# A change to a kernel

A Trainium2 kernel in Tile. Each change is traced through the code before it is run; then its result is given, and at the end why.

## The inputs

From the reference program:

~~~python
D_MODEL = 1024
BATCH = 1
SEQ = 256
DEPTH = 2
HEAD_DIM = 64
A_HEADS = 4
A_KEY_DIM = 64
A_VAL_DIM = 64
A_CHUNK = 16
B_CHANNELS = 256
B_KERNEL = 31
C_HEADS = 4
C_PATTERNS = ((128, 1), (512, 4), (2048, 16))
C_BLOCK = 64
D_HEADS = 4
D_KV_HEADS = 2
D_HALF_WINDOW = 128
ROPE_THETA = 500000.0
ROPE_DIM = HEAD_DIM // 4
FFN_DIM = 2816
N_EXPERTS = 8
TOP_K = 2
EXPERT_DIM = 3584
MOE_BLOCK = 128
A_WIDTH = A_HEADS * A_VAL_DIM
B_WIDTH = B_CHANNELS
C_WIDTH = C_HEADS * HEAD_DIM
D_WIDTH = D_HEADS * HEAD_DIM
MIX_WIDTH = A_WIDTH + B_WIDTH + C_WIDTH + D_WIDTH
IN_SIZES = (A_HEADS * A_KEY_DIM, A_HEADS * A_KEY_DIM, A_HEADS * A_KEY_DIM, A_WIDTH, A_WIDTH,
            B_CHANNELS, B_CHANNELS,
            C_WIDTH, C_WIDTH, C_WIDTH,
            D_WIDTH, D_KV_HEADS * HEAD_DIM, D_KV_HEADS * HEAD_DIM)
IN_WIDTH = sum(IN_SIZES)
DEEPNORM_ALPHA = (2 * DEPTH) ** 0.25
DEEPNORM_BETA = (8 * DEPTH) ** -0.25
LN_EPS = 1e-5
RMS_EPS = 1e-6
NEG_INF = -1e30
def setup_inputs(seed: int = 0) -> dict:
    key = jax.random.key(seed)
    ks = jax.random.split(key, 24)
    nrm = lambda k, shape, scale: jax.random.normal(k, shape, jnp.float32) * scale
    n_dense = (DEPTH + 1) // 2
    n_moe = DEPTH // 2
    return {
        "x": nrm(ks[0], (BATCH, SEQ, D_MODEL), 1.0),
        "c": nrm(ks[1], (BATCH, D_MODEL), 1.0),
        "positions": jnp.broadcast_to(jnp.arange(SEQ, dtype=jnp.int32), (BATCH, SEQ)),
        "w_ada": nrm(ks[2], (DEPTH, D_MODEL, 6 * D_MODEL), 0.1 * D_MODEL ** -0.5),
        "b_ada": nrm(ks[3], (DEPTH, 6 * D_MODEL), 0.01),
        "w_in": nrm(ks[4], (DEPTH, D_MODEL, IN_WIDTH), D_MODEL ** -0.5),
        "w_out": nrm(ks[5], (DEPTH, MIX_WIDTH, D_MODEL), DEEPNORM_BETA * MIX_WIDTH ** -0.5),
        "a_lower_bound": nrm(ks[6], (DEPTH, A_HEADS * A_KEY_DIM), 0.5),
        "a_norm_w": 1.0 + nrm(ks[7], (DEPTH, A_VAL_DIM), 0.02),
        "b_conv_w": nrm(ks[8], (DEPTH, B_KERNEL, B_CHANNELS), B_KERNEL ** -0.5),
        "b_conv_b": nrm(ks[9], (DEPTH, B_CHANNELS), 0.02),
        "b_norm_w": 1.0 + nrm(ks[10], (DEPTH, B_CHANNELS), 0.02),
        "b_norm_b": nrm(ks[11], (DEPTH, B_CHANNELS), 0.02),
        "d_sink": nrm(ks[12], (DEPTH, D_HEADS), 1.0),
        "ln_w": 1.0 + nrm(ks[13], (DEPTH, 2, D_MODEL), 0.02),
        "ln_b": nrm(ks[14], (DEPTH, 2, D_MODEL), 0.02),
        "ffn_w_up": nrm(ks[15], (n_dense, D_MODEL, 2 * FFN_DIM), D_MODEL ** -0.5),
        "ffn_w_down": nrm(ks[16], (n_dense, FFN_DIM, D_MODEL), DEEPNORM_BETA * FFN_DIM ** -0.5),
        "moe_router": nrm(ks[17], (n_moe, D_MODEL, N_EXPERTS), D_MODEL ** -0.5),
        "moe_w_up": nrm(ks[18], (n_moe, N_EXPERTS, D_MODEL, 2 * EXPERT_DIM), D_MODEL ** -0.5),
        "moe_w_down": nrm(ks[19], (n_moe, N_EXPERTS, EXPERT_DIM, D_MODEL), DEEPNORM_BETA * EXPERT_DIM ** -0.5),
    }
def setup_inputs(seed=0):
    import zlib
    import numpy as np
    out = dict(_drawn_inputs(seed))
    spreads = {}
    factors = {'b_ada': 3.317,
     'a_lower_bound': 4.691,
     'a_norm_w': 23.037,
     'b_conv_b': 4.759,
     'b_norm_w': 23.973,
     'b_norm_b': 8.0,
     'd_sink': 70.593}
    for name, (base, spread) in spreads.items():
        noise = np.random.default_rng([zlib.crc32(name.encode()), seed]).standard_normal(out[name].shape)
        drawn = base * np.exp(spread * noise) if base else spread * noise
        out[name] = __import__('jax').numpy.asarray(drawn.astype(out[name].dtype))
    for name, factor in factors.items():
        out[name] = (out[name] * factor).astype(out[name].dtype)
    return out
~~~

## The kernel

This version passes the check below. Parts that the changes do not touch are left out, as marked.

~~~python
import math
from contextlib import ExitStack
import numpy as np
import concourse.bass as bass
from concourse import mybir
F32 = mybir.dt.float32
F32R = mybir.dt.float32r
I32 = mybir.dt.int32
U32 = mybir.dt.uint32
U8 = mybir.dt.uint8
AF = mybir.ActivationFunctionType
ALU = mybir.AluOpType
AX = mybir.AxisListType
P = 128
S = 256
NB = S // P
D = 1024
KD = D // P
DEPTH = 2
NH = 4
HD = 64
CONV = 31
PAD = CONV // 2
ROPE = 16
HR = ROPE // 2
THETA = 500000.0
FFN = 2816
NE = 8
EDIM = 3584
FB = 256
NFB = FFN // FB
NEB = EDIM // FB
ALPHA = (2 * DEPTH) ** 0.25
LN_EPS = 1e-5
RMS_EPS = 1e-6
NEG = -1e30
RING = 10
RAW = 4
AHEAD = 1
PAIRS = 5
PROJ = (1, 0)
MIX = (6, 3)
FEED = (2, 2, 2, 3, 3, 3, 3, 3, 3, 3, 0)
PACKED = 4 * P + HR
SMALL = 5 * P + HR + HD
LEVELS = (1, 2, 4, 8, 16, 32)
def shape_constants():
    t = np.arange(S)
    d = np.abs(t[:, None] - t[None, :])
    mult = (d <= 64).astype(np.int64) + (t[:, None] % 4 == t[None, :] % 4) + (t[:, None] % 16 == t[None, :] % 16)
    with np.errstate(divide="ignore"):
        bias_c = np.where(mult > 0, 8.0 * np.log(np.maximum(mult, 1)), 8.0 * NEG).astype(np.float32)
    bias_d = np.where(d <= 128, 0.0, 8.0 * NEG).astype(np.float32)
    bias = np.stack([bias_c, bias_d]).reshape(2, NB, P, S).transpose(2, 0, 1, 3)
    s, u = np.meshgrid(np.arange(P), np.arange(P), indexing="ij")
    masks = []
    for h in LEVELS:
        same = (s // (2 * h)) == (u // (2 * h))
        masks.append(same & (s // h % 2 != u // h % 2))
    masks.append(s == u)
    masks = np.stack(masks, axis=1).astype(np.float32)
    inv = (np.float64(THETA) ** (-np.arange(HR) * (2.0 / ROPE))).astype(np.float32)
    small = np.zeros((P, SMALL), np.float32)
    small[:, 0:P] = np.eye(P)
    small[:, P:2 * P] = s < u
    small[:, 2 * P:3 * P] = 1.0
# ... lines 67 to 71 left out
    return {
        "k_bias": np.ascontiguousarray(bias),
        "k_masks": np.ascontiguousarray(masks),
        "k_small": small,
    }
def lay_out(i):
# ... lines 78 to 81 left out
    o["pos"] = n["positions"].reshape(NB, P).T
    o["w_ada"] = n["w_ada"].reshape(DEPTH, D, 6, KD, P).transpose(0, 2, 3, 4, 1).reshape(DEPTH, 6, KD // 2, 2, P, D).transpose(0, 1, 2, 4, 3, 5)
    o["b_ada_c"] = n["b_ada"].reshape(DEPTH, 6, KD, P).transpose(3, 0, 1, 2)
    cols = np.arange(3072)
    aq, aff, afb, ai, ag, bv, bg, cq, ck, cv = [cols[256 * j:256 * j + 256] for j in range(10)]
# ... lines 87 to 90 left out
    o["w_in"] = n["w_in"][:, :, order].reshape(DEPTH, 2, 4, P, 6, 512).transpose(0, 4, 1, 3, 2, 5)
    o["w_out"] = n["w_out"].reshape(DEPTH, 4, 2, P, D).transpose(0, 1, 3, 2, 4)
    lb = n["a_lower_bound"].reshape(DEPTH, NH, HD).transpose(2, 0, 1)
    o["lb"] = np.concatenate([lb, lb], axis=0)
    o["a_norm_w"] = n["a_norm_w"]
    cw = n["b_conv_w"].reshape(DEPTH, CONV, 2, P).transpose(3, 0, 2, 1)
    cb = [n[k].reshape(DEPTH, 2, P).transpose(2, 0, 1)[..., None] for k in ("b_conv_b", "b_norm_w", "b_norm_b")]
    o["conv"] = np.concatenate([cw] + cb, axis=3)
    o["sink"] = n["d_sink"].reshape(1, DEPTH * NH)
    ln = np.stack([n["ln_w"], n["ln_b"]], axis=2)
    o["ln"] = ln.reshape(DEPTH, 2, 2, D)
    o["ln_c"] = ln.reshape(DEPTH, 2, 2, KD, P).transpose(4, 0, 1, 2, 3)
    def up(w, nb):
        lead = w.shape[:-2]
        w = w.reshape(*lead, 2, 4, P, 2, nb, FB)
        k = len(lead)
        return w.transpose(*range(k), k + 4, k, k + 2, k + 1, k + 3, k + 5)
    o["f_up"] = up(n["ffn_w_up"][0], NFB)
    o["f_dn"] = n["ffn_w_down"][0].reshape(NFB, 2, P, D).transpose(0, 2, 1, 3)
    o["router"] = n["moe_router"][0].reshape(KD, P, NE).transpose(1, 0, 2)
    o["m_up"] = up(n["moe_w_up"][0], NEB)
    o["m_dn"] = n["moe_w_down"][0].reshape(NE, NEB, 2, P, D).transpose(0, 1, 3, 2, 4)
    o.update(shape_constants())
    return {k: np.ascontiguousarray(v) for k, v in o.items()}
OUTS = {"out": ((S, D), F32)}
def trunk(tc, a, dbg=None):
    nc = tc.nc
    ctx = ExitStack()
    V, A, T, G = nc.vector, nc.scalar, nc.tensor, nc.gpsimd
    const = ctx.enter_context(tc.tile_pool(name="const", bufs=1))
    base = ctx.enter_context(tc.tile_pool(name="base", bufs=1))
    sml = ctx.enter_context(tc.tile_pool(name="sml", bufs=2))
    psm = ctx.enter_context(tc.tile_pool(name="psm", bufs=1, space=bass.MemoryType.PSUM))
    psa = ctx.enter_context(tc.tile_pool(name="psa", bufs=2, space=bass.MemoryType.PSUM))
    def show(name, ap):
        if dbg is not None and name in dbg:
            nc.gpsimd.dma_start(a[name], ap)
    def bank(tag):
        return psm.tile([P, 512], F32, name=tag, bufs=count[tag])
    def acc2():
        return psa.tile([P, 2, 512], F32, name="acc")
    mix = ExitStack()
    work = mix.enter_context(tc.tile_pool(name="mix", bufs=1))
    count = {"pa": 2, "pb": 1, "pc": 1, "wp": 4, "hT": 4, "qS": 2, "FL": 2, "qk": 2, "qT": 2, "att": 2, "attT": 2,
             "aff": 2}
    def s4(name, tag, dt=F32):
        return work.tile([P, 1024], dt, name=name, tag=tag, bufs=count.get(tag, 1))
    def s2(name, tag):
        return work.tile([P, 512], F32, name=name, tag=tag, bufs=count.get(tag, 1))
    def s1(name, dt=F32):
        return base.tile([P, 256], dt, name=name, tag="k1", bufs=8)
    lo_, hi_ = slice(0, HD), slice(HD, P)
    sc = work.tile([P, D], F32, name="sc")
    nc.scalar.dma_start(sc, a["c"].to_broadcast([P, D]))
    small = const.tile([P, SMALL], F32, name="small")
    nc.scalar.dma_start(small, a["k_small"])
    ident, tri, ones = small[:, 0:P], small[:, P:2 * P], small[:, 2 * P:3 * P]
    slots, inv = small[:, 3 * P:4 * P], small[:, 4 * P:4 * P + HR]
    fold, place = small[:, PACKED:PACKED + HD], small[:, PACKED + HD:PACKED + HD + P]
    bac = const.tile([P, DEPTH, 6, KD], F32, name="bac")
    nc.scalar.dma_start(bac, a["b_ada_c"])
    x = const.tile([P, NB, D], F32, name="x")
    nc.scalar.dma_start(x, a["x"].rearrange("(b p) d -> p b d", p=P))
    lnc = const.tile([P, DEPTH, 2, 2, KD], F32, name="lnc")
    lbr = work.tile([P, DEPTH, NH], F32, name="lbr")
    mraw = s4("mraw", "FL")[:, 0:(len(LEVELS) + 1) * P].rearrange("p (m t) -> p m t", t=P)
    conv = work.tile([P, DEPTH, 2, CONV + 3], F32, name="conv")
    anw = work.tile([P, DEPTH, HD], F32, name="anw")
    pos = work.tile([P, NB], I32, name="pos")
    bias = work.tile([P, 2, NB, S], F32, name="bias")
    sink = const.tile([P, DEPTH * NH], F32, name="sink")
    rtr = const.tile([P, KD, NE], F32, name="rtr")
    def later_loads():
        for t, src in ((lnc, a["ln_c"]), (lbr, a["lb"]), (mraw, a["k_masks"]), (conv, a["conv"]), (pos, a["pos"]), (bias, a["k_bias"]),
                       (sink, a["sink"].to_broadcast([P, DEPTH * NH])), (rtr, a["router"])):
            nc.sync.dma_start(t, src)
        for l in range(DEPTH):
            nc.sync.dma_start(anw[:, l], a["a_norm_w"][l:l + 1, :].to_broadcast([P, HD]))
        V.tensor_copy(masks, mraw)
    def raw(name):
        return base.tile([P, 2048], F32, name=name, tag="raw", bufs=RAW)
    def split_w(src, name):
        w = raw(name)
        nc.sync.dma_start(w, src)
        return halves(w, name)
    def halves(w, name, at=None):
        out = []
        for j in range(2):
            wj = w[:, 1024 * j:1024 * j + 1024]
            if at is not None:
                pair = pairs[(2 * at + j) % PAIRS]
            else:
                pair = work.tile([P, 2, 1024], F32R, name=f"{name}{j}", tag="wp", bufs=count["wp"])
            split(pair[:, 0], pair[:, 1], wj)
            out.append((pair[:, 0], pair[:, 1]))
        return out
    def mm3(ps, xh, xl, wh, wl, first, last):
        T.matmul(ps, xh, wh, start=first, stop=False)
        T.matmul(ps, xh, wl, start=False, stop=False)
        T.matmul(ps, xl, wh, start=False, stop=last)
    def split(h, lo, src):
        A.copy(h, src)
        V.tensor_sub(lo, src, h.bitcast(F32))
    def rsqrt(v, eps, n):
        tile_ = lambda nm: s1(nm) if n == S else sml.tile([P, n], F32, name=nm, tag=f"{nm}{n}")
        ve, y, q = tile_("rs_v"), tile_("rs_y"), tile_("rs_q")
        V.tensor_scalar(ve, v, eps, None, op0=ALU.add)
        V.tensor_scalar(y.bitcast(U32), ve.bitcast(U32), 1, None, op0=ALU.logical_shift_right)
        V.tensor_scalar(y.bitcast(I32), y.bitcast(I32), -1.0, float(0x5F3759DF), op0=ALU.mult, op1=ALU.add)
        for _ in range(3):
            if n == 1:
                V.scalar_tensor_tensor(q, y, y[:, 0:1], ve, op0=ALU.mult, op1=ALU.mult)
            else:
                V.tensor_mul(q, y, y)
                V.tensor_mul(q, q, ve)
            V.tensor_scalar(q, q, -0.5, 1.5, op0=ALU.mult, op1=ALU.add)
            V.tensor_mul(y, y, q)
        return y
    def halves_T(name, tags=(("hT", "hT"), ("hT", "hT"))):
        return [[s4(f"{name}{q}{j}", tags[q][j], F32R).rearrange("p (k t) -> p k t", k=4) for j in range(2)] for q in range(2)]
    def affine(name, ps, q, cw, cb, n=P):
        t = s2(name, "aff")
        for j in range(4):
            k = 4 * q + j
            sl = slice(j * n, (j + 1) * n)
            if j % 2:
                A.activation(t[:, sl], ps[:, sl], AF.Identity, scale=cw[:, k:k + 1], bias=cb[:, k:k + 1])
            else:
                V.tensor_scalar(t[:, sl], ps[:, sl], cw[:, k:k + 1], cb[:, k:k + 1], op0=ALU.mult, op1=ALU.add)
        return t
    def transposed(src, b, q):
        ps = bank("pa")
        for j in range(4):
            k = 4 * q + j
            T.transpose(ps[:, j * P:(j + 1) * P], src[:, k * P:(k + 1) * P], ident)
        return ps
    def to_T(src, b, q, hT, cw, cb):
        t = affine("hTf", transposed(src, b, q), q, cw, cb)
        h, lo = [u[:, :, b * P:(b + 1) * P] for u in hT[q]]
        split(h, lo, t.rearrange("p (j t) -> p j t", j=4))
    A.activation(sc, sc, AF.Silu)
    mods = {}
    def ada_steps(todo):
        for l, piece in todo:
            c = mods[l, piece] = const.tile([P, KD], F32, name=f"mod{l}{piece}")
            for k in range(0, KD, 2):
                w = raw("wada")
                nc.sync.dma_start(w, a["w_ada"][l, piece, k // 2].rearrange("p j d -> p (j d)"))
                for i in range(2):
                    wi = w[:, D * i:D * i + D]
                    V.tensor_tensor_reduce(wi, wi, sc, 1.0, 0.0, ALU.mult, ALU.add, c[:, k + i:k + i + 1])
                if k == KD - 2:
                    V.scalar_tensor_tensor(c, c, float(piece in (1, 2, 4, 5)), bac[:, l, piece], op0=ALU.add, op1=ALU.add)
                yield
    ada = ada_steps([(0, 1), (0, 0), (0, 2), (0, 4), (0, 3), (0, 5), (1, 1), (1, 0), (1, 2), (1, 4), (1, 3), (1, 5)])
    def feed(n):
        for _ in range(n):
            next(ada, None)
    def gate_rows(l, piece, c):
        last = (l, piece) == (DEPTH - 1, 5)
        r = (base if last else work).tile([P, D], F32, name=f"gate{l}{piece}", tag="glast" if last else "gate", bufs=1)
        for h in range(2):
            diag = s2("gdiag", "aff")
            V.tensor_mul(diag.rearrange("p (k t) -> p k t", k=4), ident[:, None, :].to_broadcast([P, 4, P]),
                         c[:, 4 * h:4 * h + 4, None].to_broadcast([P, 4, P]))
            ps = bank("pc")
            T.matmul(ps, ones, diag, start=True, stop=True)
            A.copy(r[:, 512 * h:512 * h + 512], ps)
        return r
    def ln_cols(l, j, sc1, sh):
        cw, cb = [const.tile([P, KD], F32, name=f"{n}{l}{j}") for n in ("cw", "cb")]
        V.tensor_mul(cw, lnc[:, l, j, 0], sc1)
        V.tensor_mul(cb, lnc[:, l, j, 1], sc1)
        V.tensor_add(cb, cb, sh)
        return cw, cb
    def residual(b, y, g1):
        t = s4("ln_t", "qk")
        V.tensor_mul(t, y, g1)
        xb = x[:, b]
        V.scalar_tensor_tensor(xb, xb, ALPHA, t, op0=ALU.mult, op1=ALU.add)
        st = sml.tile([P, 2, 6], F32, name="bn_st")
        for q in range(2):
            V.bn_stats(st[:, q], xb[:, 512 * q:512 * q + 512])
        mv = sml.tile([P, 2], F32, name="bn_mv")
        V.bn_aggr(mv, st)
        return mv, rsqrt(mv[:, 1:2], LN_EPS, 1)
    def normalise(b, mv, r):
        xh = s4("ln_xh", "qT")
        V.tensor_scalar(xh, x[:, b], mv[:, 0:1], r, op0=ALU.subtract, op1=ALU.mult)
        return xh
    def norm_affine(l, j, xn):
        for q in range(2):
            n = slice(512 * q, 512 * q + 512)
            wb = []
            for r in range(2):
                t = base.tile([P, 512], F32, name="lnr", tag="lnr", bufs=2)
                nc.gpsimd.dma_start(t, a["ln"][l, j, r:r + 1, n].to_broadcast([P, 512]))
                wb.append(t)
            for b in range(NB):
                G.tensor_mul(x[:, b, n], xn[b][:, n], wb[0])
                G.tensor_add(x[:, b, n], x[:, b, n], wb[1])
    cos = work.tile([P, NB, HR], F32, name="cos")
    sin = work.tile([P, NB, HR], F32, name="sin")
    def rotary_tables():
        pf = sml.tile([P, NB], F32, name="posf")
        V.tensor_copy(pf, pos)
        an = sml.tile([P, NB, HR], F32, name="ang")
        for b in range(NB):
            V.tensor_scalar(an[:, b], inv, pf[:, b:b + 1], None, op0=ALU.mult)
        n_i = sml.tile([P, NB, HR], I32, name="n_i")
        n_f = sml.tile([P, NB, HR], F32, name="n_f")
        V.tensor_scalar(n_f, an, 1.0 / (2 * math.pi), None, op0=ALU.mult)
        V.tensor_copy(n_i, n_f)
        V.tensor_copy(n_f, n_i)
# ... lines 305 to 307 left out
        for c in (c1, c2, c3):
            V.scalar_tensor_tensor(an, n_f, -c, an, op0=ALU.mult, op1=ALU.add)
        lim = 3.1415925
        V.tensor_scalar(an, an, lim, -lim, op0=ALU.min, op1=ALU.max)
        A.activation(sin, an, AF.Sin)
        A.activation(an, an, AF.Abs)
        V.tensor_scalar(an, an, -1.0, math.pi / 2, op0=ALU.mult, op1=ALU.add)
        A.activation(cos, an, AF.Sin)
    lbt = const.tile([P, NH], F32, name="lbt")
    direction = const.tile([P, 2], F32, name="direction")
    for j, rows in enumerate((lo_, hi_)):
        V.memset(direction[rows, j:j + 1], 1.0)
        V.memset(direction[rows, 1 - j:2 - j], 0.0)
    omlb = const.tile([P, NH], F32, name="omlb")
    def lower_bounds():
        m = sml.tile([P, NH], F32, name="lb_m")
        V.tensor_max(m, lbr[:, 0], lbr[:, 1])
        e = sml.tile([P, DEPTH, NH], F32, name="lb_e")
        for l in range(DEPTH):
            V.tensor_sub(e[:, l], lbr[:, l], m)
        A.activation(e, e, AF.Exp)
        V.tensor_add(m, e[:, 0], e[:, 1])
        V.reciprocal(m, m)
        for l in range(DEPTH):
            V.tensor_mul(e[:, l], e[:, l], m)
        V.tensor_add(lbt, e[:, 0], e[:, 1])
        V.tensor_sub(lbt, lbt, e[:, 0])
        V.tensor_scalar(omlb, lbt, -1.0, 1.0, op0=ALU.mult, op1=ALU.add)
    masks = work.tile([P, len(LEVELS) + 1, P], U8, name="masks")
    cu = work.tile([P, 2, S + 2 * PAD], F32, name="cu")
    for e in (0, PAD + S):
        V.memset(cu[:, :, e:e + PAD], 0.0)
    def mixer(l, hT, meanwhile):
        def weights(chunk):
            for q in range(2):
                for j, w in enumerate(split_w(a["w_in"][l, chunk, q], "win")):
                    for i in range(2):
                        yield 4 * q + 2 * j + i, [t[:, 512 * i:512 * i + 512] for t in w]
            feed(PROJ[l])
        def tokens(chunk, out):
            ac = acc2()
            ps = [ac[:, b] for b in range(NB)]
            for k, (wh, wl) in weights(chunk):
                for b in range(NB):
                    tb = slice(b * P, (b + 1) * P)
                    mm3(ps[b], *[t[:, k % 4, tb] for t in hT[k // 4]], wh, wl, k == 0, k == KD - 1)
            for b in range(NB):
                out(b, ps[b])
        def channels(chunk):
            ac = [acc2() for _ in range(2)]
            ps = [ac[c // 2][:, c % 2, 0:S] for c in range(4)]
            for k, (wh, wl) in weights(chunk):
                xh, xl = [t[:, k % 4] for t in hT[k // 4]]
                for c in range(4):
                    cs = slice(c * P, (c + 1) * P)
                    T.matmul(ps[c], wh[:, cs], xh, start=k == 0, stop=False)
                    T.matmul(ps[c], wh[:, cs], xl, start=False, stop=False)
                    T.matmul(ps[c], wl[:, cs], xh, start=False, stop=k == KD - 1)
            return ps
        blocks = lambda t: t.rearrange("p (b n) -> p b n", b=NB)
        heads = lambda t: t.rearrange("p (h d) -> p h d", h=NH)
        pz = channels(0)
        meanwhile()
        gates = group_a_gates(l, pz)
        qt = s4("qt", "qS").rearrange("p (b h j d) -> p b h j d", b=NB, h=NH, j=2)
        vt = blocks(s2("vt", "vt"))
        def take_q(b, ps):
            for j in range(2):
                A.copy(qt[:, b, :, j], heads(ps[:, 0:256]))
            A.copy(vt[:, b], ps[:, 256:512])
        tokens(1, take_q)
        pb = channels(5)
        gb = s2("gb", "cs").rearrange("p (j t) -> p j t", j=2)
        for j in range(2):
            A.activation(gb[:, j], pb[2 + j], AF.Sigmoid)
            V.tensor_mul(cu[:, j, PAD:PAD + S], pb[j], gb[:, j])
        vc, gt = blocks(s2("vc", "vc")), blocks(s2("gt", "gt"))
        def take_g(b, ps):
            A.copy(vc[:, b], ps[:, 0:256])
            A.activation(gt[:, b], ps[:, 256:512], AF.Sigmoid)
            V.tensor_mul(gt[:, b], ps[:, 256:512], gt[:, b])
            V.tensor_mul(heads(gt[:, b]), heads(gt[:, b]), anw[:, l, None, :].to_broadcast([P, NH, HD]))
        tokens(4, take_g)
        qk = [blocks(s4(f"qk{j}", "qk")) for j in range(2)]
        for j in range(2):
            tokens(2 + j, lambda b, ps: A.copy(qk[j][:, b], ps))
        yT = halves_T(f"yT{l}", (("U", "W"), ("hT", "hT")))
        def put(k0, y):
            ps = bank("pa" if k0 == 0 else "pb").rearrange("p (j t) -> p j t", j=2)
            for j in range(2):
                for b in range(NB):
                    T.transpose(ps[:, j, b * P:(b + 1) * P], y[:, b, j * P:(j + 1) * P], ident)
            split(*[t[:, k0 % 4:k0 % 4 + 2] for t in yT[k0 // 4]], ps)
        cd, ga = group_cd(l, qk, vc, put), group_a(l, *gates, qt, vt, gt, put)
        gb = group_b(l, *[t[:, 2:4] for t in yT[0]])
        next(cd)
        for i, _ in enumerate(ga):
            if i >= 2:
                next(cd, None)
            if i >= 2:
                next(gb, None)
        feed(MIX[l])
        for g in (cd, gb):
            for _ in g:
                pass
        return yT
    def project_out(l, yT):
        accs = [acc2() for _ in range(NB)]
        tail = KD - 2
        def step(k, b, w):
            wh, wl = w
            tb = slice(b * P, (b + 1) * P)
            for h in range(2):
                n = slice(512 * h, 512 * h + 512)
                mm3(accs[b][:, h], *[t[:, k % 4, tb] for t in yT[k // 4]], wh[:, n], wl[:, n], k == 0, k == KD - 1)
        ws = []
        for k in range(KD):
            if k % 2 == 0:
                ws += split_w(a["w_out"][l, k // 2], "wout")
            if k < tail:
                for b in range(NB):
                    step(k, b, ws[k])
        for b in range(NB):
            for k in range(tail, KD):
                step(k, b, ws[k])
        return accs
    def group_a_gates(l, pz):
        F, U = s4("gF", "FL"), s4("gU", "U")
        hv = lambda t: t.rearrange("p (h t) -> p h t", h=NH)
        for h in range(NH):
            A.activation(hv(F)[:, h], pz[h], AF.Sigmoid)
            A.activation(hv(U)[:, h], pz[h], AF.Sigmoid, scale=-1.0)
            if l > 0:
                V.tensor_scalar(hv(F)[:, h], hv(F)[:, h], omlb[:, h:h + 1], lbt[:, h:h + 1], op0=ALU.mult, op1=ALU.add)
                V.tensor_scalar(hv(U)[:, h], hv(U)[:, h], omlb[:, h:h + 1], None, op0=ALU.mult)
        return F, U
    def group_a(l, F, U, qt, vt, gt, put):
        hv = lambda t: t.rearrange("p (h t) -> p h t", h=NH)
        W = s4("gW", "W")
        for b in range(NB):
            tb = slice(b * P, (b + 1) * P)
            ps = bank("pa")
            for h in range(NH):
                T.transpose(ps[:, h * P:(h + 1) * P], qt[:, b, h].rearrange("p j d -> p (j d)"), ident)
            A.activation(hv(W)[:, :, tb], hv(ps), AF.Sigmoid)
            V.tensor_mul(hv(W)[:, :, tb], hv(W)[:, :, tb], hv(ps))
        sc_ = [hv(s4(f"gS{b}", "qS")) for b in range(NB)]
        def products(b, left, right):
            tb = slice(b * P, (b + 1) * P)
            ps = bank("pa")
            for h in range(NH):
                T.matmul(ps[:, h * P:(h + 1) * P], hv(left)[:, h, tb], hv(right)[:, h, tb], start=True, stop=True)
            return hv(ps)
        def take(b, m, ps):
            if m is None:
                for rows, cols in ((lo_, hi_), (hi_, lo_)):
                    A.copy(sc_[b][rows, :, b * P + cols.start:b * P + cols.stop], ps[rows, :, cols])
            else:
                V.copy_predicated(sc_[b][:, :, b * P:(b + 1) * P], masks[:, m, None, :].to_broadcast([P, NH, P]), ps)
        def grow(t, Tt, n, left, right, b):
            v = t.rearrange("p (h b m j n) -> p h b m j n", h=NH, b=NB, j=2, n=n)[:, :, b]
            f = Tt.rearrange("p (h b m j) -> p h b m j", h=NH, b=NB, j=2)[:, :, b]
            for rows, j in ((left, 0), (right, 1)):
                V.tensor_mul(v[rows, :, :, j], v[rows, :, :, j],
                             f[rows, :, :, 1 - j, None].to_broadcast([HD, NH, P // (2 * n), n]))
        ps = [products(b, U, W) for b in range(NB)]
        for b in range(NB):
            take(b, len(LEVELS), ps[b])
        yield
        V.tensor_mul(W, W, F)
        Tt = F
        for i, n in enumerate(LEVELS + (64,)):
            blk = lambda t: t.rearrange("p (m j n) -> p m j n", j=2, n=n)
            L = s4("gL", "FL")
            for j in range(2):
                A.activation(blk(L)[:, :, j], blk(U)[:, :, j], AF.Copy, scale=direction[:, j:j + 1])
            ps = [products(b, L, W) for b in range(NB)]
            m = 1024 // (2 * n)
# ... lines 486 to 488 left out
            if n < 64:
                T2 = work.tile([P, 512 >> i % 2], F32, name=f"gT{i % 2}", bufs=1)[:, 0:m]
                V.tensor_mul(T2, tt[:, :, 0], tt[:, :, 1])
            for b in range(NB):
                grow(W, Tt, n, hi_, lo_, b)
                take(b, i if n < 64 else None, ps[b])
            if n < 64:
                Tt = T2
            yield
        for rows, sb, tb in ((lo_, 0, 1), (hi_, 1, 0)):
            ps = bank("pa")
            for h in range(NH):
                T.matmul(ps[:, h * P:(h + 1) * P], hv(U)[rows, h, sb * P:(sb + 1) * P],
                         hv(W)[rows, h, tb * P:(tb + 1) * P], start=True, stop=True)
            A.copy(sc_[sb][:, :, tb * P:(tb + 1) * P], hv(ps))
        ya = s2("ya", "ya").rearrange("p (b n) -> p b n", b=NB)
        for b in range(NB):
            ps = bank("pa")
            for h in range(NH):
                for sb in range(NB):
                    T.matmul(ps[:, h * HD:(h + 1) * HD], sc_[sb][:, h, b * P:(b + 1) * P],
                             vt[:, sb, h * HD:(h + 1) * HD], start=sb == 0, stop=sb == NB - 1)
            y = ya[:, b]
            A.activation(y, ps[:, 0:256], AF.Square)
            ss = sml.tile([P, NH], F32, name="gss")
            V.reduce_sum(ss, hv(y), axis=AX.X)
            V.tensor_scalar(ss, ss, 1.0 / HD, None, op0=ALU.mult)
            r = rsqrt(ss, RMS_EPS, NH)
            V.tensor_mul(y, ps[:, 0:256], gt[:, b])
            V.tensor_mul(hv(y), hv(y), r[:, :, None].to_broadcast([P, NH, HD]))
        show(f"d_ya{l}", ya)
        put(0, ya)
    def group_b(l, yh, yl):
        y = s2("cy", "cy").rearrange("p (j t) -> p j t", j=2)
        for j in range(2):
            wj = lambda t: conv[:, l, j, t:t + 1]
            V.tensor_scalar(y[:, j], cu[:, j, 0:S], wj(0), wj(CONV), op0=ALU.mult, op1=ALU.add)
            for t in range(1, CONV):
                V.scalar_tensor_tensor(y[:, j], cu[:, j, t:t + S], wj(t), y[:, j], op0=ALU.mult, op1=ALU.add)
                if t % 10 == 0:
                    yield
        yield
        ps = bank("pa").rearrange("p (b n) -> p b n", b=NB)
        yt = s2("csq", "cs").rearrange("p (b n) -> p b n", b=NB)
        for b in range(NB):
            for j in range(2):
                T.transpose(ps[:, b, j * P:(j + 1) * P], y[:, j, b * P:(b + 1) * P], ident)
        st, mv = sml.tile([P, NB, 6], F32, name="cb_st"), sml.tile([P, NB, 2], F32, name="cb_mv")
        for b in range(NB):
            V.bn_stats(st[:, b], ps[:, b])
            V.bn_aggr(mv[:, b], st[:, b])
        r = rsqrt(mv[:, :, 1], LN_EPS, NB)
        for b in range(NB):
            V.tensor_scalar(yt[:, b], ps[:, b], mv[:, b, 0:1], r[:, b:b + 1], op0=ALU.subtract, op1=ALU.mult)
        ps = bank("pa").rearrange("p (j t) -> p j t", j=2)
        for j in range(2):
            for b in range(NB):
                T.transpose(ps[:, j, b * P:(b + 1) * P], yt[:, b, j * P:(j + 1) * P], ident)
            A.activation(y[:, j], ps[:, j], AF.Silu, scale=conv[:, l, j, CONV + 1:CONV + 2], bias=conv[:, l, j, CONV + 2:CONV + 3])
        show(f"d_yb{l}", y)
        split(yh, yl, y)
    def group_cd(l, qk, vc, put):
        for q, nh in ((qk[0], 8), (qk[1], 6)):
            v = q[:, :, 0:nh * HD].rearrange("p b (h d) -> p b h d", h=nh)
            for b in range(NB):
                x1, x2 = v[:, b, :, 0:HR], v[:, b, :, HR:ROPE]
                cb, sb_ = [t[:, b, None, :].to_broadcast([P, nh, HR]) for t in (cos, sin)]
                t = [sml.tile([P, nh, HR], F32, name=f"ro{nh}{j}") for j in range(4)]
# ... lines 557 to 564 left out
        for g, nchunk in ((0, 4), (1, 3)):
            for c0 in range(0, nchunk, 2):
                ps = bank("pb").rearrange("p (c t) -> p c t", c=2)
                n = min(2, nchunk - c0)
                for c in range(n):
                    for b in range(NB):
                        T.transpose(ps[:, c, b * P:(b + 1) * P], qk[g][:, b, (c0 + c) * P:(c0 + c + 1) * P], ident)
                A.copy(qv[g][:, c0:c0 + n], ps[:, 0:n])
        yield
        heads = []
        for h in range(NH):
            heads.append((0, h // 2, 2 + h // 2, (lo_, hi_)[h % 2], lambda sb, h=h: vc[:, sb, h * HD:(h + 1) * HD]))
        for h in range(NH):
            kv = h // 2
            heads.append((1, h % 2, 2, (lo_, hi_)[kv],
                          lambda sb, kv=kv: qk[1][:, sb, 384 + kv * HD:384 + (kv + 1) * HD]))
        for g in range(2):
            y = s2("ycd", "ycd").rearrange("p (b n) -> p b n", b=NB)
            for b in range(NB):
                ls = sml.tile([P, NH], F32, name="ls")
# ... lines 585 to 587 left out
                for i, pair in enumerate(pairs):
                    hs = slice(pair[0], pair[1] + 1, pair[1] - pair[0])
                    ps = ac[:, i].rearrange("p (h t) -> p h t", h=2)
                    for j, h in enumerate(pair):
                        ti, qc, kc, rows, _ = heads[4 * g + h]
                        T.matmul(ps[:, j], qv[ti][rows, qc, b * P:(b + 1) * P], qv[ti][rows, kc, :], start=True, stop=True)
                    s = s2("att", "att").rearrange("p (h t) -> p h t", h=2)
                    mx, nm = [sml.tile([P, 2], F32, name=n) for n in ("mx", "nm")]
                    for j in range(2):
                        V.tensor_tensor_reduce(s[:, j], ps[:, j], bias[:, g, b], 0.125, -3e38, ALU.add, ALU.max, mx[:, j:j + 1])
                    if g == 1:
                        sk = sink[:, l * NH:(l + 1) * NH][:, hs]
                        V.tensor_max(mx, mx, sk)
                    V.tensor_scalar(nm, mx, -1.0, None, op0=ALU.mult)
                    for j, h in enumerate(pair):
                        A.activation(s[:, j], s[:, j], AF.Exp, bias=nm[:, j:j + 1], accum_out=ls[:, h:h + 1])
                    if g == 1:
                        es = sml.tile([P, 2], F32, name="es")
                        V.tensor_add(es, sk, nm)
                        A.activation(es, es, AF.Exp)
                        V.tensor_add(ls[:, hs], ls[:, hs], es)
                    pt = bank("pb")
                    for j in range(2):
                        for sb in range(NB):
                            T.transpose(pt[:, (2 * j + sb) * P:(2 * j + sb + 1) * P], s[:, j, sb * P:(sb + 1) * P], ident)
                    pT.append(s2("attT", "attT"))
                    A.copy(pT[i], pt)
                    yield
                po = bank("pb")
                for i, pair in enumerate(pairs):
                    for j, h in enumerate(pair):
                        for sb in range(NB):
                            T.matmul(po[:, h * HD:(h + 1) * HD], pT[i][:, (2 * j + sb) * P:(2 * j + sb + 1) * P],
                                     heads[4 * g + h][4](sb), start=sb == 0, stop=sb == NB - 1)
                V.reciprocal(ls, ls)
                V.tensor_mul(y[:, b].rearrange("p (h d) -> p h d", h=NH), po[:, 0:256].rearrange("p (h d) -> p h d", h=NH),
                             ls[:, :, None].to_broadcast([P, NH, HD]))
            show(f"d_y{'cd'[g]}{l}", y)
            put(4 + 2 * g, y)
    def glu_up(ws, *rows, into=None):
        ps = [bank("pa") for _ in rows]
        for i, w in enumerate(ws):
            for k in (2 * i, 2 * i + 1):
                wh, wl = [t[:, 512 * (k % 2):512 * (k % 2) + 512] for t in w]
                for p, x_ in zip(ps, rows):
                    mm3(p, *x_(k), wh, wl, k == 0, k == KD - 1)
        out = []
        for p in ps:
            g = s1("g_act")
            A.activation(g, p[:, 0:FB], AF.Silu)
            V.tensor_mul(g, g, p[:, FB:2 * FB])
            ps2 = bank("pb")
            for j in range(2):
                T.transpose(ps2[:, j * P:(j + 1) * P], g[:, j * P:(j + 1) * P], ident)
            gh, gl = into or [s1(n, F32R).rearrange("p (j t) -> p j t", j=2) for n in ("g_h", "g_l")]
            split(gh, gl, ps2[:, 0:FB].rearrange("p (j t) -> p j t", j=2))
            out.append((gh, gl))
        return out
    def glu_down(ac, g, wd, first, last):
        gh, gl = g
        for j in range(2):
            wh, wl = wd[j]
            for h in range(2):
                n = slice(512 * h, 512 * h + 512)
                mm3(ac[:, h], gh[:, j], gl[:, j], wh[:, n], wl[:, n], first and j == 0, last and j == 1)
    def up_weights(src):
        for q in range(2):
            yield from split_w(src[q], "wup")
    def ffn(hT):
        accs = [acc2() for _ in range(NB)]
        rows = [lambda k, tb=slice(b * P, (b + 1) * P): [t[:, k % 4, tb] for t in hT[k // 4]] for b in range(NB)]
        def downs(f, gs):
            wd = split_w(a["f_dn"][f], "fdn")
            for b in range(NB):
                glu_down(accs[b], gs[b], wd, f == 0, f == NFB - 1)
        prev = None
        for f in range(NFB):
# ... lines 665 to 667 left out
            prev = gs
            feed(FEED[f])
            if f == 5:
                mods["gate"] = gate_rows(0, 5, mods[0, 5])
        downs(NFB - 1, prev)
        return accs
    order = [(g, i) for f in range(NEB + 1) for g, i in ((f, 0), (f, 1), (f - 1, 2)) if 0 <= g < NEB]
    def fetch(n):
        e, (f, i) = n // len(order), order[n % len(order)]
        nc.sync.dma_start(ring[n % RING], a["m_up"][e, f, i] if i < 2 else a["m_dn"][e, f])
    ring, pairs = [], []
    def start_fetching():
        for i in range(RING):
            ring.append(raw("ring") if i < RAW else work.tile([P, 2048], F32, name="rawb", bufs=RING - RAW))
            fetch(i)
    def moe(xn, cw, cb, g2):
        lg = sml.tile([P, NB, NE], F32, name="lg")
        ind = const.tile([P, NB, NE], F32, name="ind")
        gate = const.tile([P, NB, NE], F32, name="gate")
        rank = const.tile([P, 2, NB, NE], F32, name="rank")
        for b in range(NB):
            hf = [affine("hTr", transposed(xn[b], b, q), q, cw, cb) for q in range(2)]
            ps = bank("pc")
            for k in range(KD):
                T.matmul(ps[:, 0:NE], hf[k // 4][:, (k % 4) * P:(k % 4 + 1) * P], rtr[:, k], start=k == 0, stop=k == KD - 1)
            V.tensor_copy(lg[:, b], ps[:, 0:NE])
            top = sml.tile([P, 8], F32, name="top")
            V.max(top, lg[:, b])
            ti = sml.tile([P, 8], U32, name="topi")
            V.max_index(ti, top, lg[:, b])
            tf = sml.tile([P, 8], F32, name="topf")
            V.tensor_copy(tf, ti)
            d = sml.tile([P, 2], F32, name="topd")
# ... lines 701 to 703 left out
            o2 = sml.tile([P, 2, NE], F32, name="oh2")
# ... lines 705 to 707 left out
            for j in range(2):
                V.tensor_scalar(o2[:, j], o2[:, j], d[:, j:j + 1], None, op0=ALU.mult)
            V.tensor_add(gate[:, b], o2[:, 0], o2[:, 1])
        show("d_lg", lg)
        ps = bank("pc")
        T.matmul(ps[:, 0:NE], tri, ind[:, 0], start=True, stop=True)
        T.matmul(ps[:, 8:16], ones, ind[:, 0], start=True, stop=False)
# ... lines 715 to 717 left out
        for r in range(2):
            V.tensor_scalar(rank[:, r], ps[:, 0:16].rearrange("p (b e) -> p b e", b=NB), float(-P * r), None, op0=ALU.add)
        cnt = const.tile([P, NE], I32, name="cnt")
        V.tensor_copy(cnt, ps[:, 16:24])
        counts = [nc.values_load(cnt[0:1, e:e + 1], min_val=0, max_val=S) for e in range(NE)]
        pairs.extend(work.tile([P, 2, 1024], F32R, name=f"pair{i}") for i in range(PAIRS))
        fa = [s4(f"facc{b}", f"facc{b}") for b in range(NB)]
        flag = const.tile([P, NE], F32, name="flag")
        V.tensor_scalar(flag, ps[:, 16:24], HD + 0.5, None, op0=ALU.is_lt)
        accs = [acc2() for _ in range(2)]
        xes = [work.tile([P, KD, P, 2], F32R, name=f"xe{i}") for i in range(2)]
        pTs = [work.tile([P, NB, P], F32, name=f"pT{i}") for i in range(2)]
        def gather(e, r, n, xe, pT, tag="pc"):
# ... lines 731 to 735 left out
            sel, wgt = [work.tile([P, NB, P], F32, name=nm) for nm in ("sel", "wgt")]
# ... lines 737 to 751 left out
        def scatter(ac, pT):
            y = s4("y_e", "qk")
            for q in range(2):
                A.copy(y[:, 512 * q:512 * q + 512], ac[:, q])
            for b in range(NB):
                for q in range(2):
                    n = slice(512 * q, 512 * q + 512)
                    ps = bank("pc")
                    T.matmul(ps, pT[:, b], y[:, n], start=True, stop=True)
                    V.tensor_add(fa[b][:, n], fa[b][:, n], ps)
        def meet(out, x, w, first, last):
            for i in range(2):
                T.matmul(out, x.rearrange("p t j -> p (t j)"), w[i], start=first and i == 0, stop=last and i == 1)
        def packed_up(n, ws, xe):
            ps = bank("pa")
            for k in range(KD):
# ... lines 768 to 779 left out
        def packed_down(n, ac, gp, wd, first, last):
            for j in range(2):
                for h in range(2):
                    meet(ac[:, h], gp[:, j], [w[:, 512 * h:512 * h + 512] for w in wd[j]], first and j == 0, last and j == 1)
        def full_up(n, ws, xe):
            return glu_up(ws, lambda k: (xe[:, k, :, 0], xe[:, k, :, 1]))[0]
        def part(e, f, i):
            n = e * len(order) + order.index((f, i))
            if n in ahead:
                return ahead[n]
            out = halves(ring[n % RING], "wup" if i < 2 else "mdn", n)
            if n + RING < NE * len(order):
                fetch(n + RING)
            return out
        def full_down(n, *rest):
            glu_down(*rest)
        def take_in():
            for b in range(NB):
                V.tensor_mul(fa[b], fa[b], g2)
                V.scalar_tensor_tensor(x[:, b], x[:, b], ALPHA, fa[b], op0=ALU.mult, op1=ALU.add)
        def prepare(e):
            gather(e, 0, P, xes[e % 2], pTs[e % 2], "pc" if e else "pa")
        def expert(e, main, over):
            parts = [(main, xes[e % 2], accs[e % 2])]
            def ups(f):
                ws = [w for i in range(2) for w in part(e, f, i)]
                return [(packed_up if n < P else full_up)(n, ws, xe) for n, xe, _ in parts]
            def downs(f, gs):
                wd = part(e, f, 2)
                for (n, _, ac), g in zip(parts, gs):
                    (packed_down if n < P else full_down)(n, ac, g, wd, f == 0, f == NEB - 1)
            if over:
                xo = work.tile([P, KD * P * 2], F32R, name="xo")[:, 0:KD * over * 2].rearrange("p (k t j) -> p k t j", k=KD, j=2)
                po = work.tile([P, NB, P], F32, name="pTo")
# ... lines 814 to 856 left out
        for b in range(NB):
            st = sml.tile([P, 2, 6], F32, name="bn_st")
# ... lines 859 to 864 left out
            mv = sml.tile([P, 2], F32, name="bn_mv")
# ... lines 866 to 875 left out
    for l in range(DEPTH):
# ... lines 877 to 880 left out
        def meanwhile():
            if l == 0:
                later_loads()
                lower_bounds()
                rotary_tables()
        yT = mixer(l, hT, meanwhile)
# ... lines 887 to 889 left out
        accs = project_out(l, yT)
# ... lines 891 to 899 left out
        else:
            st = [residual(b, ys[b], g1) for b in range(NB)]
            mix.close()
            work = ctx.enter_context(tc.tile_pool(name="moe", bufs=1))
# ... lines 904 to 918 left out
def kernel(**inputs):
# ... lines 920 to 924 left out
    aps = {k: nc.dram_tensor(k, v.shape, mybir.dt.from_np(v.dtype), kind="ExternalInput").ap() for k, v in arrays.items()}
    for k, (shape, dt) in OUTS.items():
        aps[k] = nc.dram_tensor(k, shape, dt, kind="ExternalOutput").ap()
# ... lines 928 to 932 left out
~~~

## The check

Each version is built for the chip and then run in the instruction-level simulator with its race detector on. The run must end, and the outputs must be finite and agree with the reference within bounds. A version can fail by a data race, a semaphore race, a deadlock, NaN or inf, wrong values, a read of memory that it has not written, or a refusal by the build. The simulator fills memory that was never written with NaN and refuses most reads of bytes that still belong to an earlier tile. Tile gives a tile its slot at its first write; tiles of one tag take their slots in the order in which the code first writes them, while other ready work may be reordered; a deadlock over slots is found when the kernel is built.

## Change 1, to the kernel above

~~~diff
--- before.py
+++ after.py
@@ -36,6 +36,8 @@
 NEG = -1e30
 RING = 10
 RAW = 4
+KS = (0, 1, 4, 5, 6, 7, 2, 3)
+TAIL = 4
 AHEAD = 1
 PAIRS = 5
 PROJ = (1, 0)
@@ -334,9 +336,12 @@
         V.tensor_sub(lbt, lbt, e[:, 0])
         V.tensor_scalar(omlb, lbt, -1.0, 1.0, op0=ALU.mult, op1=ALU.add)
     masks = work.tile([P, len(LEVELS) + 1, P], U8, name="masks")
-    cu = work.tile([P, 2, S + 2 * PAD], F32, name="cu")
+    cu = work.tile([P, S + 2 * PAD], F32, name="cu")
+    cup = work.tile([P, 2, S + 2 * PAD], F32R, name="cup")
     for e in (0, PAD + S):
-        V.memset(cu[:, :, e:e + PAD], 0.0)
+        V.memset(cu[:, e:e + PAD], 0.0)
+        for i in range(2):
+            A.activation(cup[:, i, e:e + PAD], ident[:, 0:PAD], AF.Copy, scale=0.0)
     def mixer(l, hT, meanwhile):
         def weights(chunk):
             for q in range(2):
@@ -380,7 +385,8 @@
         gb = s2("gb", "cs").rearrange("p (j t) -> p j t", j=2)
         for j in range(2):
             A.activation(gb[:, j], pb[2 + j], AF.Sigmoid)
-            V.tensor_mul(cu[:, j, PAD:PAD + S], pb[j], gb[:, j])
+            V.tensor_mul(gb[:, 1] if j else cu[:, PAD:PAD + S], pb[j], gb[:, j])
+        split(cup[:, 0, PAD:PAD + S], cup[:, 1, PAD:PAD + S], gb[:, 1])
         vc, gt = blocks(s2("vc", "vc")), blocks(s2("gt", "gt"))
         def take_g(b, ps):
             A.copy(vc[:, b], ps[:, 0:256])
@@ -406,6 +412,14 @@
                 next(cd, None)
             if i >= 2:
                 next(gb, None)
+        cd, ga = group_cd(l, qk, vc, put), group_a(l, *gates, qt, vt, gt, put)
+        gb = group_b(l, *[t[:, 2:4] for t in yT[0]])
+        next(cd)
+        for i, _ in enumerate(ga):
+            if i >= 3:
+                next(cd, None)
+            if i >= 2:
+                next(gb, None)
         feed(MIX[l])
         for g in (cd, gb):
             for _ in g:
@@ -413,22 +427,24 @@
         return yT
     def project_out(l, yT):
         accs = [acc2() for _ in range(NB)]
-        tail = KD - 2
+        def fetch_w(k, ws):
+            if k % 2 == 0:
+                ws[k], ws[k + 1] = split_w(a["w_out"][l, k // 2], "wout")
         def step(k, b, w):
             wh, wl = w
             tb = slice(b * P, (b + 1) * P)
             for h in range(2):
                 n = slice(512 * h, 512 * h + 512)
-                mm3(accs[b][:, h], *[t[:, k % 4, tb] for t in yT[k // 4]], wh[:, n], wl[:, n], k == 0, k == KD - 1)
-        ws = []
-        for k in range(KD):
-            if k % 2 == 0:
-                ws += split_w(a["w_out"][l, k // 2], "wout")
-            if k < tail:
-                for b in range(NB):
-                    step(k, b, ws[k])
+                mm3(accs[b][:, h], *[t[:, k % 4, tb] for t in yT[k // 4]], wh[:, n], wl[:, n], k == KS[0], k == KS[-1])
+        ws = {}
+        for k in KS[:-TAIL]:
+            fetch_w(k, ws)
+            for b in range(NB):
+                step(k, b, ws[k])
+        for k in KS[-TAIL:]:
+            fetch_w(k, ws)
         for b in range(NB):
-            for k in range(tail, KD):
+            for k in KS[-TAIL:]:
                 step(k, b, ws[k])
         return accs
     def group_a_gates(l, pz):
@@ -520,13 +536,23 @@
         put(0, ya)
     def group_b(l, yh, yl):
         y = s2("cy", "cy").rearrange("p (j t) -> p j t", j=2)
-        for j in range(2):
-            wj = lambda t: conv[:, l, j, t:t + 1]
-            V.tensor_scalar(y[:, j], cu[:, j, 0:S], wj(0), wj(CONV), op0=ALU.mult, op1=ALU.add)
-            for t in range(1, CONV):
-                V.scalar_tensor_tensor(y[:, j], cu[:, j, t:t + S], wj(t), y[:, j], op0=ALU.mult, op1=ALU.add)
-                if t % 10 == 0:
-                    yield
+        wj = lambda t: conv[:, l, 0, t:t + 1]
+        wp = work.tile([P, 2, CONV], F32R, name="conv_w")
+        split(wp[:, 0], wp[:, 1], conv[:, l, 1, 0:CONV])
+        ps = bank("pc")[:, 0:S]
+        for t in range(CONV):
+            dg = work.tile([P, 2, P], F32R, name="dg", bufs=3)
+            for i in range(2):
+                A.activation(dg[:, i], ident, AF.Copy, scale=wp[:, i, t:t + 1].bitcast(F32))
+            for i, k in ((0, 0), (0, 1), (1, 0)):
+                T.matmul(ps, dg[:, i], cup[:, k, t:t + S], start=t == i == k == 0, stop=t == CONV - 1 and i == 1)
+            if t == 0:
+                V.tensor_scalar(y[:, 0], cu[:, 0:S], wj(0), wj(CONV), op0=ALU.mult, op1=ALU.add)
+            else:
+                V.scalar_tensor_tensor(y[:, 0], cu[:, t:t + S], wj(t), y[:, 0], op0=ALU.mult, op1=ALU.add)
+            if t % 5 == 4:
+                yield
+        A.activation(y[:, 1], ps, AF.Identity, bias=conv[:, l, 1, CONV:CONV + 1])
         yield
         ps = bank("pa").rearrange("p (b n) -> p b n", b=NB)
         yt = s2("csq", "cs").rearrange("p (b n) -> p b n", b=NB)
~~~

### Trace

1. The diff, hunk by hunk.
 - Constants: `KS` (an order of eight k indices) and `TAIL = 4`.
 - `cu` shrinks to `[P, 286]` F32; new `cup` `[P, 2, 286]` F32R; both edge strips are zeroed, `cup` by `A.activation(..., scale=0.0)` from `ident`.
 - Mixer gating: j=0 writes `cu`, j=1 writes `gb[:, 1]`, then `split` fills `cup`.
 - Mixer interleave: eight lines are added after the existing loop. They create `cd`, `ga` and `gb` again and run a second loop, with tags `qS`, `FL`, `U`, `W`, `pa`, `pb`, `qk` and `ycd`.
 - `project_out`: k follows `KS`; the last four k run per b; `ws` becomes a dict, tag `wp` with 4 buffers.
 - `group_b`: channel half 1 moves to TensorE with diagonal weights `dg` (3 buffers), `wp`, and PSUM tag `pc`.

2. `KS` covers 0, 1, 4, 5, 6, 7, 2, 3, each once. `start` is set at k=0 and `stop` at k=3. `fetch_w` acts on even k only, and each even k is followed by its odd partner, so `ws` is complete before `step`. The head uses the pairs for 0, 1, 4, 5. The tail needs four `wp` tiles (6, 7, 2, 3) live together, and `"wp": 4` allows four. Closed by `count["wp"]`.

3. Is `cup` written wherever it is read? Strips 0..14 and 271..285 come from the activation, columns 15..270 from `split`. A tap reads `t:t + S`: t=0 reads 0..255, t=15 reads 15..270, t=30 reads 30..285. All are inside 286. `cu` has the same ranges, with its middle written at j=0. For j=1 the multiply reads `pb[1]` (PSUM) and `gb[:, 1]` (SBUF) and writes `gb[:, 1]` in place, element by element. One PSUM input is what the Trainium skill's PSUM page allows VectorE. No fault here.

4. The conv product: `dg` is diagonal, so `dg.T @ cup` scales each channel by its own tap. The pairs (0,0), (0,1), (1,0) form the three-term split product. `start` is true only when `t == i == k == 0`, i.e. at the first matmul; `stop` is at t=30, i=1. The bias is added by the Identity activation. The `pc` tile is held through the generator; other `pc` users (`gate_rows`, `moe`) lie outside it. The arithmetic closes.

5. Does the added interleave block replace the old one? The hunk has no minus line there. The context lines `next(cd, None)` and `next(gb, None)` belong to the first loop, and the first `cd, ga = ...` stands just above the hunk, unchanged. So one `mixer` call runs `group_a` to its end twice. `group_cd` and `group_b` are started, left partway, and started afresh.

6. Counts in the first loop. `ga` yields once after the diagonal and once per element of `LEVELS + (64,)`, i.e. 1 + 7 = 8, so i = 0..7. `gb` advances at i = 2..7, six times. It yields at t = 4, 9, 14, 19, 24, 29, so the first `group_b` stops after tap 29, before its `split(yh, yl, y)`. Exhausting `ga` runs its tail, including `put(0, ya)`. The second `ga` is a new generator with the same `gates`, `qt`, `vt` and `put`.

7. Which tile does the first `put(0, ya)` write? `put` splits into `yT[k0 // 4]`, here `yT[0]`, whose tiles come from `halves_T(f"yT{l}", (("U", "W"), ...))`. Tags `U` and `W` are not in `count`, so `count.get(tag, 1)` gives one slot each. Tag `W` is also used by `W = s4("gW", "W")`, and tag `U` by `gU`.

8. First writes of tag `W` in code order under the change: gW of the first `group_a`; yT[0] lo at the first `put(0, ya)`; gW of the second `group_a`, at `A.activation(hv(W)[:, :, tb], hv(ps), AF.Sigmoid)`. The third needs the only slot, so yT[0] lo must be released. A release follows all accessors of a tile. Those of yT[0] lo include the second `put(0, ya)`, the second `group_b`'s split, and `project_out`. The second `put(0, ya)` transposes the second `ya`, which comes from products of the second gW. So the second gW waits for yT[0] lo, and yT[0] lo waits for work that needs the second gW. That is a cycle.

9. Tag `U` forms another. The first `put(0, ya)` writes yT[0] hi into the slot of `gU`. `gU` is still read by the second run's `products(b, U, W)`, so its release waits for the second gW. By step 8's order that gW follows yT[0] lo, which the same first `put` writes.

10. Tag `qS` has two slots. First writes: `qt`, first `gS0`, first `gS1`. `qt` is now also read by the second run's `T.transpose(..., qt[:, b, h]...)`, so it keeps its slot past the first run. `gS0` is needed until the `ya` matmuls, where `sb` alternates between `sc_[0]` and `sc_[1]` in one PSUM tile. First `gS1` therefore waits for `qt`. Can the second run's transposes run early? They need a `pa` tile, later in tag order than the first run's. First-run `products(1, U, W)` holds one `pa` bank until `take(1, ...)`, which needs `gS1`. Level n=1's b=0 bank is freed by `take(0, ...)`, but its b=1 bank then holds the other. Both `pa` slots are stuck and the transposes cannot start.

11. Would reordering of ready work undo this? It does not change the order of first writes within a tag, and steps 8 and 10 use only that order, one-slot or two-slot counts, and data dependence.

12. Values are a secondary matter. The second `group_a` would reread `gates`, and the rotary step on `qk` would be applied again if its left-out lines write in place; those lines are left out and are not needed. The abandoned `pc` bank would meet a fresh `start` while its first group has had no `stop`.

13. Space: `cu` drops 1144 bytes, while `cup` adds 2288, `wp` 248 and `dg` 3 × 1024 per partition, about 4.5 KB net. The total cannot be formed from the printed lines.

14. Weighing: the conv rewrite and the `KS` order hold. The duplicated interleave is met on every schedule, already in layer 0, and closes waits over slots in tags `qS`, `U` and `W`. A slot cycle is found when the kernel is built, ahead of any wrong value. The forecast is a deadlock over tile slots.

Verdict before the run: it deadlocks (chance of passing: 3 in 100).

### Result

The version deadlocked.

~~~text
DeadlockException: Deadlock detected!
Tile lnr_2616 (needed by I-2617, InstDMACopy from kernel.py::289) is waiting for a slot of tag 'lnr' (without tag= or offset=, a tile's tag is its name) of pool 'base' (bufs=2); all of that tag's slots are held by lnr_2608, lnr_2610.
Tile gT0_1014 (needed by I-1015, InstTensorTensor from kernel.py::507) is waiting for a slot of tag 'gT0' (without tag= or offset=, a tile's tag is its name) of pool 'mix' (bufs=1); all of that tag's slots are held by gT0_908.
Tile gS1_879 (needed by I-891, InstCopyPredicated from kernel.py::482) is waiting for a slot of tag 'qS' of pool 'mix' (bufs=2); all of that tag's slots are held by gS0_878, qt_368.
Tile pa_919 (needed by I-920, InstMatmult from kernel.py::475) is waiting for a slot of tag 'pa' (without tag= or offset=, a tile's tag is its name) of pool 'psm' (bufs=2); all of that tag's slots are held by pa_885, pa_901.
Tile gL_999 (needed by I-1000, InstActivation from kernel.py::499) is waiting for a slot of tag 'FL' of pool 'mix' (bufs=2); all of that tag's slots are held by gF_358, gL_916.
Tile wout0_2439 (needed by I-2440, InstTensorCopy from kernel.py::194) is waiting for a slot of tag 'wp' of pool 'mix' (bufs=4); all of that tag's slots are held by wout0_2375, wout0_2407, wout1_2378, wout1_2410.
Tile conv_w_5566 (needed by I-5567, InstTensorCopy from kernel.py::194) is waiting for a slot of tag 'conv_w' (without tag= or offset=, a tile's tag is its name) of pool 'mix' (bufs=1); all of that tag's slots are held by conv_w_4881.
Tile dg_4906 (needed by I-4907, InstActivation from kernel.py::546) is waiting for a slot of tag 'dg' (without tag= or offset=, a tile's tag is its name) of pool 'mix' (bufs=3); all of that tag's slots are held by dg_4885, dg_4892, dg_4899.
Tile wada_2713 (needed by I-2714, InstDMACopy from kernel.py::240) is waiting for a slot of tag 'raw' of pool 'base' (bufs=4); all of that tag's slots are held by wout_2437, wout_2445, wup_2628, wup_2660.
[cut]
~~~

## Trying a fix

Step 10 found this fault: gS1_879 waits for tag qS, held by gS0_878 and qt_368, while pa_885 and pa_901 fill tag pa against pa_919. The second run keeps qt_368 in use. The old interleave must go; the added one, with its `i >= 3`, stays.

~~~diff
--- before.py
+++ after.py
@@ -409,12 +409,4 @@
         next(cd)
         for i, _ in enumerate(ga):
-            if i >= 2:
-                next(cd, None)
-            if i >= 2:
-                next(gb, None)
-        cd, ga = group_cd(l, qk, vc, put), group_a(l, *gates, qt, vt, gt, put)
-        gb = group_b(l, *[t[:, 2:4] for t in yT[0]])
-        next(cd)
-        for i, _ in enumerate(ga):
             if i >= 3:
                 next(cd, None)
~~~

With one `group_a` per `mixer` call, `qt` is last read before `gS1` needs its slot, and `gW` and `gU` are released before `put(0, ya)`. `cd` now advances five times and `gb` six; both are drained afterwards. The remaining risks are the roughly 4.5 KB of added tiles and a fault in the F32R convolution that the build never reached. Neither shows in the printed lines, so a pass is likely. Chance of passing: 88 in 100.

The patched version passed the check.

Two statements of the try need mending. With the `next(cd)` before the loop counted, `cd` advances six times, five of them in the loop. The build did reach the convolution: the message shows the one slot of `conv_w` held by conv_w_4881, a tile of layer 1, so layer 0's tiles of that tag had already been released. What it never reached was the run in the simulator.

The pass confirms that one interleave frees the slots, and that the space and the F32R convolution hold in the check; the patched version was not run on a chip. The patch cures the fault. It gives up no intended part: the added loop stays with its `i >= 3`, and only the older loop goes. No other printed place needs the same mending. The conv and `KS` hunks were not tested alone.

## Why change 1 failed

The deciding rule has two parts: a slot is freed only after all accessors of its tile, and, as the check's text says, tiles of one tag are first written in code order. The message shows the slots that were held.

Before the change, the transposes of a single `group_a` call were the last readers of `qt`. They come before the first write of `gS1`, so the two slots of `qS` were enough.

On a chip. The build stops while the instructions are being ordered, so no program exists and nothing reaches a chip.

On a chip. The build stops while the instructions are being ordered, so no program exists and nothing reaches a chip.

The trace in hindsight. Step 10 decided it and holds. Recounted: 8 yields of `group_a`, 6 advances of `group_b` stopping after tap 29, 4464 bytes of net growth.

The cycles over `W` and `U` in steps 8 and 9 follow from one slot each, but the printed part of the message does not show those tags. Step 12's double rotary rests on left-out lines and was not run; the patched version has one `group_cd` call and one `group_b` call, which is drained, so it lacks that doubt and the abandoned `pc` bank. Its pass supports the conv and `KS` steps.

To carry over. When a diff adds a loop that re-creates generators, check whether the old loop was removed; if not, list the tiles the second run reads again (`qt`, the gates) and ask whether the first run needs their slots, under the same tags, before it can finish.
